# A change to a kernel

A Trainium2 kernel in Tile for eight cores. Each change is traced through the code before it is run; then its result is given, and at the end why.

## The inputs

From the reference program:

~~~python
D_MODEL = 1024
BATCH = 1
SEQ = 256
DEPTH = 2
N_EVEN = (DEPTH + 1) // 2
N_ODD = DEPTH // 2
EPS = 1e-6
CHUNK = 128
A_WIDTH = D_MODEL // 2
A_HEADS = 8
A_HEAD_DIM = A_WIDTH // A_HEADS
B_WIDTH = D_MODEL // 2
POOL_WINDOWS = (2, 4, 8, 16)
B_GROUPS = len(POOL_WINDOWS)
B_GROUP_DIM = B_WIDTH // B_GROUPS
IN_E = 2 * A_WIDTH + B_WIDTH
MIX_E = A_WIDTH + B_WIDTH
C_WIDTH = D_MODEL
CONV_K = 31
D_FF_DENSE = 2816
N_EXPERTS = 8
TOP_K = 2
D_FF_EXPERT = 3584
kernel_name = "hybrid_gmlp_pool_conformer_moe_trunk"
_drawn_inputs = setup_float32
def setup_float32(seed: int = 0) -> dict:
    key = jax.random.key(0)
    ks = iter(jax.random.split(key, 40))
    f32 = jnp.float32
    def nrm(shape, fan_in):
        return jax.random.normal(next(ks), shape, f32) * (fan_in ** -0.5)
    def gain(shape):
        return 1.0 + 0.05 * jax.random.normal(next(ks), shape, f32)
    def bias(shape):
        return 0.02 * jax.random.normal(next(ks), shape, f32)
    tri = jnp.tril(jnp.ones((CHUNK, CHUNK), f32))
    return {
        "x": jax.random.normal(next(ks), (BATCH, SEQ, D_MODEL), f32),
        "norm_mix_e": gain((N_EVEN, D_MODEL)),
        "w_in_e": nrm((N_EVEN, D_MODEL, IN_E), D_MODEL),
        "sgu_norm": gain((N_EVEN, A_WIDTH)),
        "w_spatial": nrm((N_EVEN, A_HEADS, CHUNK, CHUNK), CHUNK) * tri,
        "b_spatial": gain((N_EVEN, A_HEADS, CHUNK)),
        "w_pool": nrm((N_EVEN, B_GROUPS, B_GROUP_DIM, B_GROUP_DIM), B_GROUP_DIM),
        "pool_scale": gain((N_EVEN, B_WIDTH)),
        "w_out_e": nrm((N_EVEN, MIX_E, D_MODEL), MIX_E),
        "norm_ffn_e": gain((N_EVEN, D_MODEL)),
        "w_gate_d": nrm((N_EVEN, D_MODEL, D_FF_DENSE), D_MODEL),
        "w_up_d": nrm((N_EVEN, D_MODEL, D_FF_DENSE), D_MODEL),
        "w_down_d": nrm((N_EVEN, D_FF_DENSE, D_MODEL), D_FF_DENSE),
        "norm_mix_o": gain((N_ODD, D_MODEL)),
        "w_pw1": nrm((N_ODD, D_MODEL, 2 * C_WIDTH), D_MODEL),
        "b_pw1": bias((N_ODD, 2 * C_WIDTH)),
        "w_dw": nrm((N_ODD, CONV_K, C_WIDTH), CONV_K),
        "b_dw": bias((N_ODD, C_WIDTH)),
        "ln_g": gain((N_ODD, C_WIDTH)),
        "ln_b": bias((N_ODD, C_WIDTH)),
        "w_pw2": nrm((N_ODD, C_WIDTH, D_MODEL), C_WIDTH),
        "b_pw2": bias((N_ODD, D_MODEL)),
        "norm_ffn_o": gain((N_ODD, D_MODEL)),
        "w_router": nrm((N_ODD, D_MODEL, N_EXPERTS), D_MODEL),
        "w_gate_x": nrm((N_ODD, N_EXPERTS, D_MODEL, D_FF_EXPERT), D_MODEL),
        "w_up_x": nrm((N_ODD, N_EXPERTS, D_MODEL, D_FF_EXPERT), D_MODEL),
        "w_down_x": nrm((N_ODD, N_EXPERTS, D_FF_EXPERT, D_MODEL), D_FF_EXPERT),
        "norm_final": gain((D_MODEL,)),
    }
def setup_float32(seed=0):
    import zlib
    import numpy as np
    out = dict(_drawn_inputs(seed))
    spreads = {}
    factors = {'sgu_norm': 2.767, 'ln_b': 4.752, 'b_pw2': 4.061}
    for name, (base, spread) in spreads.items():
        noise = np.random.default_rng([zlib.crc32(name.encode()), seed]).standard_normal(out[name].shape)
        drawn = base * np.exp(spread * noise) if base else spread * noise
        out[name] = __import__('jax').numpy.asarray(drawn.astype(out[name].dtype))
    for name, factor in factors.items():
        out[name] = (out[name] * factor).astype(out[name].dtype)
    return out
def setup_inputs():
    return {k: jnp.asarray(v).astype(jnp.bfloat16) for k, v in setup_float32(0).items()}
~~~

## The kernel

This version passes the check below.

~~~python
import numpy as np
import ml_dtypes
from concourse import mybir
import concourse.bass as bass
BF = mybir.dt.bfloat16
F32 = mybir.dt.float32
I32 = mybir.dt.int32
FH = mybir.dt.float16
ALU = mybir.AluOpType
ACT = mybir.ActivationFunctionType
AX = mybir.AxisListType
ALL8 = ("core_a", "core_b", "hbm")
GROUPS = [list(range(8))]
EPS = 1e-6
WINDOWS = (2, 4, 8, 16)
def input_shard_spec():
    return {
        "sgu_norm": (None, ALL8),
        "w_spatial": (None, ALL8, None, None),
        "b_spatial": (None, ALL8, None),
        "w_out_e": (None, None, ALL8),
        "w_gate_d": (None, None, ALL8),
        "w_up_d": (None, None, ALL8),
        "w_down_d": (None, ALL8, None),
        "w_dw": (None, None, ALL8),
        "b_dw": (None, ALL8),
        "ln_g": (None, ALL8),
        "ln_b": (None, ALL8),
        "w_pw2": (None, None, ALL8),
        "b_pw2": (None, ALL8),
        "w_router": (None, ALL8, None),
        "w_gate_x": (None, ALL8, None, None),
        "w_up_x": (None, ALL8, None, None),
        "w_down_x": (None, ALL8, None, None),
    }
def _tables():
    s = np.arange(256)[:, None]
    t = np.arange(256)[None, :]
    ident = np.eye(128, dtype=np.float32)
    tri = (np.arange(128)[:, None] < np.arange(128)[None, :]).astype(np.float32)
    iota = np.broadcast_to(np.arange(128, dtype=np.float32)[None, :], (128, 128))
    rows = []
    for r in range(8):
        win = WINDOWS[r // 2]
        cnt = np.minimum(t + 1, win).astype(np.float32)
        m = ((s <= t) & (s > t - win)).astype(np.float32) / cnt - np.eye(256, dtype=np.float32)
        rows.append(np.concatenate([m[:128, :128], m[:128, 128:], m[128:, 128:], ident, tri, iota], axis=1))
    tab = np.concatenate(rows, axis=0).astype(np.float16)
    hot = np.zeros((8, 128, 8), np.float32)
    for r in range(8):
        hot[r, :, r] = 1.0
    return tab, hot.reshape(8 * 128, 8)
def kernel(tc, ins, outs):
    nc = tc.nc
    out = outs[0]
    tab_np, hot_np = _tables()
    tab = nc.inline_tensor(tab_np, name="ktab")
    hot = nc.inline_tensor(hot_np, name="khot")
    kid = nc.inline_tensor(np.eye(128, dtype=np.float32).astype(ml_dtypes.bfloat16), name="kid")
    pid = nc.partition_id()
    pools = [
        tc.sbuf_pool(name="sb", bufs=1),
        tc.sbuf_pool(name="wring", bufs=13),
        tc.psum_pool(name="ps", bufs=5),
        tc.psum_pool(name="pt", bufs=2),
        tc.psum_pool(name="pw", bufs=1),
    ]
    sb, ring, psp, ptp, pwp = [p.__enter__() for p in pools]
    BIG = {"esel", "xt", "xT", "ev1", "ev2", "yp", "rsb", "ev4", "ev5", "ht", "yo", "rsx", "fr", "ot"}
    TMP = {"xm2", "rsB", "tgs", "tvs", "rB1D", "rB2D", "rBlD", "mrBD", "h2b", "h2bg", "xsg", "rB1", "rB2", "rBl", "mrB", "hs1", "hs2", "t1_0", "t1_1", "t1_2", "t2", "tg", "tv", "th1", "xc", "mu", "mu2", "var", "rsl", "xm", "h3q", "h4", "h4q"}
    def S(shape, dt, name):
        if name in BIG:
            return sb.tile(shape, dt, name=name, tag="big", bufs=7)
        if name in TMP:
            return sb.tile(shape, dt, name=name, tag="tmp", bufs=9)
        return sb.tile(shape, dt, name=name)
    def PS(name="ps"):
        return psp.tile([128, 512], F32, name="ps")
    def PT(dt=BF):
        return ptp.tile([128, 1024], dt, name="pt")
    sync, act, pool, dve, pe = nc.sync, nc.scalar, nc.gpsimd, nc.vector, nc.tensor
    CAP = 96
    wz = S([128, 512], BF, "wz")
    dve.memset(wz[:], 0.0)
    ones = S([128, 128], BF, "ones")
    dve.memset(ones[:], 1.0)
    onesF = S([128, 1], F32, "onesF")
    dve.memset(onesF[:], 1.0)
    ident = S([128, 128], BF, "ident")
    ident = ident[:]
    onesH = S([128, 128], FH, "onesH")
    pool.memset(onesH[:], 1.0)
    onesM = S([128, 1], FH, "onesM")
    pool.memset(onesM[:], 1.0 / 1024.0)
    prime = S([1, 2], F32, "prime")
    act.activation(prime[:, 0:1], onesF[0:1, :], ACT.Gelu_apprx_tanh)
    wps = pwp.tile([128, 512], F32, name="wps")
    pend = [None]
    def mm(*a, **k):
        pend[0] = pe.matmul(*a, **k)
        return pend[0]
    def warm(n):
        with tc.issue_after(pend[0].ins):
            for _ in range(n):
                pe.matmul(wps[:], wz[:, 0:128], wz[:], start=True, stop=True)
    for _ in range(8):
        mm(wps[:], wz[:, 0:128], wz[:], start=True, stop=True)
    x = ins["x"]
    rowA = S([32, 128], BF, "rowA")
    dve.memset(rowA[:], 0.0)
    rows = S([128, 128], BF, "rows")
    dve.memset(rows[:], 0.0)
    R = {}
    rpos = 0
    def addrows(name, ap, n, q=None):
        nonlocal rpos
        (q or sync).dma_start(out=rows[rpos:rpos + n, :], in_=ap if isinstance(ap, bass.AP) else ap[:])
        R[name] = rpos
        rpos += n
    xt = S([128, 2, 1024], BF, "xt")
    sync.dma_start(out=xt[:, 0, :], in_=x[0, 0:128, :])
    act.dma_start(out=xt[:, 1, :], in_=x[0, 128:256, :])
    rowG = S([8, 128], BF, "rowG")
    sync.dma_start(out=ident, in_=kid[:])
    act.dma_start(out=rowG[:], in_=ins["norm_mix_e"][0].rearrange("(k p) -> k p", p=128))
    win = S([128, 8, 192], BF, "win")
    wsrc = ins["w_in_e"][0].rearrange("(k p) n -> p k n", p=128)
    for i, q in ((1, act), (0, sync), (2, sync)):
        q.dma_start(out=win[:, :, i * 64:(i + 1) * 64], in_=wsrc[:, :, bass.ds(pid * 64 + 512 * i, 64)])
    sync.dma_start(out=rowA[8:9, :], in_=ins["b_spatial"][0])
    sync.dma_start(out=rowA[9:13, :], in_=ins["pool_scale"][0].rearrange("(k p) -> k p", p=128))
    sync.dma_start(out=rowA[13:14, :], in_=ins["norm_ffn_e"][:, bass.ds(pid * 128, 128)])
    cst = S([128, 768], FH, "cst")
    sync.dma_start(out=cst[:], in_=tab[bass.ds(pid * 128, 128), :])
    m00, m01, m11 = cst[:, 0:128], cst[:, 128:256], cst[:, 256:384]
    tri, iota = cst[:, 512:640], cst[:, 640:768]
    wsp = S([128, 128], BF, "wsp")
    sync.dma_start(out=wsp[:], in_=ins["w_spatial"][0, 0])
    gB = S([128, 64], BF, "gB")
    sync.dma_start(out=gB[:], in_=ins["sgu_norm"][0, :].partition_broadcast(128))
    wpl = S([128, 4, 128], BF, "wpl")
    sync.dma_start(out=wpl[:], in_=ins["w_pool"][0].rearrange("g c d -> c g d"))
    wob = S([128, 4, 128], BF, "wob")
    wo = ins["w_out_e"][0]
    sync.dma_start(out=wob[:], in_=wo[512:1024, :].rearrange("(g p) n -> p g n", p=128))
    woA = S([128, 8, 128], FH, "woA")
    woa = S([64, 8, 128], BF, "woa")
    sync.dma_start(out=woa[:], in_=wo[0:512, :].rearrange("(r p) n -> p r n", p=64))
    xs = S([128, 2, 128], BF, "xs")
    sync.dma_start(out=xs[:], in_=x[0].rearrange("(c p) d -> p c d", p=128)[:, :, bass.ds(pid * 128, 128)])
    wgu = [ring.tile([128, 8, 352], BF, name="wblk") for _ in range(2)]
    def vecs(src, n, name):
        ptr = PT()
        pend[0] = pe.transpose(ptr[:, 0:n], src[0:n, :], ident[0:n, 0:n])
        v = S([128, n], F32, name)
        dve.tensor_copy(v[:], ptr[:, 0:n])
        return v
    vG = vecs(rowG, 8, "vG")
    todo = []
    todo.append(lambda: sync.dma_start(out=wgu[0][:], in_=ins["w_gate_d"][0].rearrange("(k p) n -> p k n", p=128)))
    todo.append(lambda: sync.dma_start(out=wgu[1][:], in_=ins["w_up_d"][0].rearrange("(k p) n -> p k n", p=128)))
    gsrc = ins["w_gate_x"][0, 0].rearrange("(k p) f -> p k f", p=128)
    usrc = ins["w_up_x"][0, 0].rearrange("(k p) f -> p k f", p=128)
    dsrc = ins["w_down_x"][0, 0].rearrange("(k p) d -> p k d", p=128)
    gblk, ublk, dblk = [], [], []
    def xload(kind, f, hh):
        def go():
            lst = gblk if kind == "g" else ublk
            if hh == 0:
                lst.append(ring.tile([128, 8, 512], BF, name="wblk"))
            src = gsrc if kind == "g" else usrc
            return sync.dma_start(out=lst[f][:, hh * 4:hh * 4 + 4, :], in_=src[:, hh * 4:hh * 4 + 4, f * 512:(f + 1) * 512])
        return go
    def dload(h, k0, n):
        def go():
            if k0 % 8 == 0:
                dblk.append(ring.tile([128, 8, 512], BF, name="wblk"))
            t = dblk[h * 4 + k0 // 8]
            return sync.dma_start(out=t[:, k0 % 8:k0 % 8 + n, :], in_=dsrc[:, k0:k0 + n, h * 512:(h + 1) * 512])
        return go
    xq = [xload(kk, f, hh) for f in range(7) for kk in ("g", "u") for hh in range(2)]
    xq += [dload(0, k0, 4) for k0 in range(0, 28, 4)]
    xq += [dload(1, k0, 4) for k0 in range(0, 24, 4)] + [dload(1, 24, 2), dload(1, 26, 2)]
    def release(fns, gate):
        for fn in fns:
            d = fn()
            tc.add_manual_dep(d.ins, gate.ins.name, mybir.DependencyInfo(mybir.DependencyClass.Sync, mybir.DependencyReason.DATA), reason="pace")
    def bulk(n, gate):
        release(xq[:n], gate)
        del xq[:n]
    def rsq(v, name):
        y = S([128, 2], F32, name + "y")
        dve.tensor_scalar(y[:].bitcast(I32), v[:].bitcast(I32), -0.5, 1597463007.0, ALU.mult, ALU.add)
        hv = S([128, 2], F32, name + "h")
        dve.tensor_scalar(hv[:], v[:], -0.5, None, ALU.mult)
        for it in range(2):
            t = S([128, 2], F32, f"{name}t{it}")
            yn = S([128, 2], F32, f"{name}n{it}")
            for c in range(2):
                dve.tensor_scalar(t[:, c:c + 1], y[:, c:c + 1], y[:, c:c + 1], hv[:, c:c + 1], ALU.mult, ALU.mult)
            for c in range(2):
                dve.tensor_scalar(yn[:, c:c + 1], t[:, c:c + 1], 1.5, y[:, c:c + 1], ALU.add, ALU.mult)
            y = yn
        return y
    def rs_of(ss, name, scale):
        v = S([128, 2], F32, name + "v")
        dve.tensor_scalar(v[:], ss, scale, EPS, ALU.mult, ALU.add)
        return rsq(v, name)
    def bcast(col, name, pout=None, off=0):
        D = S([128, 2, 128], FH, name + "D")
        for c in range(2):
            dve.tensor_scalar(D[:, c, :], ident, col[:, c:c + 1], None, ALU.mult)
        p = pout if pout is not None else PS()
        for c in range(2):
            mm(p[:, off + c * 128:off + (c + 1) * 128], onesH[:], D[:, c, :], start=True, stop=True)
        return p
    xT = S([128, 8, 256], FH, "xT")
    for k4 in range(2):
        p = PT()
        for k in range(4):
            for c in range(2):
                pend[0] = pe.transpose(p[:, k * 256 + c * 128:k * 256 + (c + 1) * 128], xt[:, c, (k4 * 4 + k) * 128:(k4 * 4 + k + 1) * 128], ident)
        for k in range(4):
            lastev = dve.tensor_scalar(xT[:, k4 * 4 + k, :], p[:, k * 256:(k + 1) * 256], vG[:, k4 * 4 + k:k4 * 4 + k + 1], None, ALU.mult)
    ssx = S([128, 2], F32, "ssx")
    junk = S([128, 1024], BF, "junk")
    junk2 = S([128, 128], BF, "junk2")
    for c in range(2):
        act.activation(junk[:], xt[:, c, :], ACT.Square, scale=1.0 / 32.0, accum_out=ssx[:, c:c + 1])
    rsg = tc.issue_after(lastev.ins)
    rsg.__enter__()
    rs0 = rs_of(ssx[:], "rs0", 1.0)
    identH = S([128, 128], FH, "identH")
    dve.tensor_copy(identH[:], ident)
    identH = identH[:]
    rsg.__exit__(None, None, None)
    uv = S([128, 2, 128], F32, "uv")
    z = S([128, 2, 64], FH, "z")
    ssv = S([128, 2], F32, "ssv")
    for c in range(2):
        p = PS()
        for k in range(8):
            mm(p[:, 0:192], xT[:, k, c * 128:(c + 1) * 128], win[:, k, :], start=(k == 0), stop=(k == 7))
        act.activation(uv[:, c, :], p[:, 0:128], ACT.Gelu_apprx_tanh, scale=rs0[:, c:c + 1])
        dve.tensor_scalar(z[:, c, :], p[:, 128:192], rs0[:, c:c + 1], None, ALU.mult)
        last_ssv = dve.scalar_tensor_tensor(junk2[:, c * 64:(c + 1) * 64], uv[:, c, 64:128], 1.0 / 512.0, uv[:, c, 64:128], ALU.mult, ALU.mult, accum_out=ssv[:, c:c + 1])
    def cast1(dst, src, pattern="R p f -> S p R f", a2a=False, extra=None, after=None):
        douts = [dst] + ([extra[0]] if extra else [])
        with tc.collective(replica_groups=GROUPS, shared_outs=douts, sems=len(douts)) as cc:
            kw = {"rearrange": "R p S f -> S p R f"} if a2a else {"repeat": pattern}
            inc = cc.remote_dma_broadcast_einops(dst, src, remote_sem=cc.sems[0], **kw)
            if extra:
                inc2 = cc.remote_dma_broadcast_einops(extra[0], extra[1], remote_sem=cc.sems[1], repeat="R p f -> S p R f")
            cc.wait_inc(cc.sems[0], inc, acquire=[dst])
            if extra:
                cc.wait_inc(cc.sems[1], inc2, acquire=[extra[0]])
    act.activation(prime[:, 1:2], uv[0:1, 1, 0:1], ACT.Silu)
    vA = vecs(rowA, 32, "vA")
    svall = S([128, 8, 2], F32, "svall")
    cast1(svall[:], ssv[:])
    g_sv = last_ssv
    release(todo, g_sv)
    warm(3)
    ab = S([128, 2, 128], FH, "ab")
    pp = PS()
    mm(pp[:, 0:64], m00, z[:, 0, :], start=True, stop=True)
    mm(pp[:, 64:128], m01, z[:, 0, :], start=True, stop=False)
    mm(pp[:, 64:128], m11, z[:, 1, :], start=False, stop=True)
    warm(4)
    dve.tensor_copy(ab[:, :, 64:128], pp[:, 0:128].rearrange("p (c f) -> p c f", c=2))
    wsm = S([128, 128], BF, "wsm")
    pool.affine_select(out=wsm[:], in_=wsp[:], pattern=[[-1, 128]], compare_op=ALU.is_ge, fill=0.0, base=0, channel_multiplier=1)
    ptr = PT()
    pe.transpose(ptr[:, 0:128], wsm[:], ident)
    wspT = S([128, 128], BF, "wspT")
    dve.tensor_copy(wspT[:], ptr[:, 0:128])
    wobs = S([128, 4, 128], FH, "wobs")
    wplT = S([128, 4, 128], BF, "wplT")
    ptr = PT()
    for g in range(4):
        pe.transpose(ptr[:, g * 128:(g + 1) * 128], wpl[:, g, :], ident)
        act.activation(wobs[:, g, :], wob[:, g, :], ACT.Copy, scale=vA[:, 9 + g:10 + g])
    act.copy(wplT[:].rearrange("p g c -> p (g c)"), ptr[:, 0:512])
    for half in range(2):
        p = PS()
        for j in range(4):
            r = half * 4 + j
            g, h = r // 2, r % 2
            mm(p[64:128, j * 128:(j + 1) * 128], wplT[:, g, h * 64:(h + 1) * 64], wobs[:, g, :], start=True, stop=True)
        act.copy(woA[64:128, half * 4:half * 4 + 4, :].rearrange("p r n -> p (r n)"), p[64:128, :])
    warm(3)
    svs = S([128, 2], F32, "svs")
    dve.tensor_reduce(svs[:], svall[:].rearrange("p r c -> p c r"), axis=AX.X, op=ALU.add)
    rsv = rs_of(svs[:], "rsv", 1.0)
    vn = S([128, 2, 64], FH, "vn")
    pm = PS()
    for c in range(2):
        dve.scalar_tensor_tensor(vn[:, c, :], uv[:, c, 64:128], rsv[:, c:c + 1], gB[:], ALU.mult, ALU.mult)
        mm(pm[:, c * 64:(c + 1) * 64], wspT[:], vn[:, c, :], start=True, stop=True)
    for c in range(2):
        dve.scalar_tensor_tensor(ab[:, c, 0:64], pm[:, c * 64:(c + 1) * 64], vA[:, 8:9], uv[:, c, 0:64], ALU.add, ALU.mult)
    act.copy(woA[0:64].rearrange("p r n -> p (r n)"), woa[:].rearrange("p r n -> p (r n)"))
    abT = S([128, 256], FH, "abT")
    ptr = PT(FH)
    for c in range(2):
        pe.transpose(ptr[:, c * 128:(c + 1) * 128], ab[:, c, :], identH)
    g1 = dve.tensor_copy(abT[:], ptr[:, 0:256])
    ev1 = S([128, 8, 256], FH, "ev1")
    cast1(ev1[:], abT[:])
    xsT = S([128, 256], F32, "xsT")
    xsg = S([128, 256], F32, "xsg")
    with tc.issue_after(g1.ins):
        with tc.issue_after(pend[0].ins):
            ptr = PT()
            for c in range(2):
                pe.transpose(ptr[:, c * 128:(c + 1) * 128], xs[:, c, :], ident)
            dve.tensor_copy(xsT[:], ptr[:, 0:256])
            dve.tensor_scalar(xsg[:], ptr[:, 0:256], vA[:, 13:14], None, ALU.mult)
    warm(5)
    def ld(out_, in_):
        return lambda: sync.dma_start(out=out_, in_=in_)
    rl = []
    def lrow(name, ap, n):
        nonlocal rpos
        rl.append(ld(rows[rpos:rpos + n, :], ap if isinstance(ap, bass.AP) else ap[:]))
        R[name] = rpos
        rpos += n
    rpos = 0
    lrow("gmown", ins["norm_mix_o"][:, bass.ds(pid * 128, 128)], 1)
    lrow("b1", ins["b_pw1"][0].rearrange("(h n) -> h n", h=2)[:, bass.ds(pid * 128, 128)], 2)
    lrow("wdw", ins["w_dw"][0], 31)
    lrow("gfown", ins["norm_ffn_o"][:, bass.ds(pid * 128, 128)], 1)
    lrow("bdw", ins["b_dw"], 1)
    lrow("lng", ins["ln_g"], 1)
    lrow("lnb", ins["ln_b"], 1)
    lrow("bp2", ins["b_pw2"], 1)
    wd = ring.tile([128, 3, 1024], BF, name="wblk")
    wp1 = S([128, 8, 256], BF, "wp1")
    w1src = ins["w_pw1"][0].rearrange("(k p) n -> p k n", p=128)
    wp2 = S([128, 8, 128], BF, "wp2")
    wr = S([128, 8], BF, "wr")
    hotT = S([128, 8], F32, "hotT")
    gfB = S([128, 2, 64], BF, "gfB")
    release(rl, g1)
    p = PS()
    for r in range(8):
        mm(p[:, 0:256], woA[:, r, :], ev1[:, r, :], start=(r == 0), stop=(r == 7))
    h1 = S([128, 256], F32, "h1")
    hb1 = S([128, 256], FH, "hb1")
    dve.scalar_tensor_tensor(hb1[:], p[:, 0:256], vA[:, 13:14], xsg[:], ALU.mult, ALU.add)
    g2h = dve.tensor_tensor(h1[:], p[:, 0:256], xsT[:], ALU.add)
    def own_ss(src, name):
        q = S([128, 256], BF, "hs" + name)
        act.activation(q[:], src, ACT.Square)
        pl = PS()
        for c in range(2):
            mm(pl[:, c:c + 1], q[:, c * 128:(c + 1) * 128], ones[:, 0:1], start=True, stop=True)
        ss = S([128, 2], F32, "ss" + name)
        return ss, act.copy(ss[:], pl[:, 0:2])
    ss1, g2 = own_ss(h1[:], "1")
    ev2 = S([128, 8, 256], FH, "ev2")
    sa1 = S([128, 8, 2], F32, "sa1")
    cast1(ev2[:], hb1[:], extra=(sa1[:], ss1[:]))
    warm(5)
    release([ld(wd[:, 0:2, :], ins["w_down_d"][0, 0:256, :].rearrange("(k p) n -> p k n", p=128)),
             ld(wd[0:96, 2, :], ins["w_down_d"][0, 256:352, :]),
             ld(wp1[:, :, 0:128], w1src[:, :, bass.ds(pid * 128, 128)]),
             ld(wp1[:, :, 128:256], w1src[:, :, bass.ds(pid * 128 + 1024, 128)]),
             ld(wp2[:], ins["w_pw2"][0].rearrange("(k p) n -> p k n", p=128)),
             ld(wr[:], ins["w_router"][0]),
             ld(hotT[:], hot[bass.ds(pid * 128, 128), :]),
             ld(gfB[:], ins["norm_final"][:].rearrange("(h n) -> h n", h=2)[:, bass.ds(pid * 64, 64)].partition_broadcast(128))], g2)
    bulk(3, g2)
    diag = S([128, 31, 128], BF, "diag")
    h1g = S([128, 256], F32, "hs2")
    hb1g = S([128, 1], F32, "hb1g")
    hbd = S([128, 31], F32, "hbd")
    with tc.issue_after(g2h.ins), tc.issue_after(pend[0].ins):
        vec = vecs(rows, 64, "vec")
        def V(name, k=0):
            i = R[name] + k
            return vec[:, i:i + 1]
        dve.tensor_scalar(h1g[:], h1[:], V("gmown"), None, ALU.mult)
        dve.tensor_scalar(hb1g[:], V("b1", 1), 0.5, None, ALU.mult)
        last = dve.tensor_scalar(hbd[:], vec[:, R["wdw"]:R["wdw"] + 31], 0.5, None, ALU.mult)
    def rstd_small(sa, name):
        st = S([128, 2], F32, name + "t")
        first = dve.tensor_reduce(st[:], sa[:].rearrange("p r c -> p c r"), axis=AX.X, op=ALU.add)
        return rs_of(st[:], name + "r", 1.0 / 1024.0), first
    actT = S([128, 3, 256], FH, "actT")
    rs1, first1 = rstd_small(sa1, "rB1")
    with tc.issue_after(g2.ins):
        for k in range(15, 20):
            act.activation(diag[:, k, :], ident, ACT.Copy, scale=hbd[:, k:k + 1])
    for k in range(15):
        dg = pool.tensor_scalar(diag[:, k, :], ident, hbd[:, k:k + 1], None, ALU.mult)
        if k == 0:
            tc.add_manual_dep(dg.ins, first1.ins.name, mybir.DependencyInfo(mybir.DependencyClass.Sync, mybir.DependencyReason.DATA), reason="pace")
    rB1 = S([128, 256], F32, "rB1")
    for f in range(3):
        fs = 128 if f < 2 else 96
        p = PS()
        for part in range(2):
            for k in range(8):
                o = f * 128
                mm(p[0:fs, part * 256:(part + 1) * 256], wgu[part][:, k, o:o + fs], ev2[:, k, :], start=(k == 0), stop=(k == 7))
            if f == 1 and part == 0:
                with tc.issue_after(pend[0].ins):
                    pb1 = bcast(rs1, "rB1")
                act.copy(rB1[:], pb1[:, 0:256])
                fl0()
        def fl(f=f, p=p, fs=fs):
            t1 = S([128, 256], F32, f"t1_{f}")
            dve.tensor_tensor(t1[0:fs], p[0:fs, 0:256], rB1[0:fs], ALU.mult)
            s1 = S([128, 256], FH, f"s1_{f}")
            act.activation(s1[0:fs], t1[0:fs], ACT.Silu)
            dve.tensor_tensor(actT[0:fs, f, :], p[0:fs, 256:512], s1[0:fs], ALU.mult)
        if f == 0:
            fl0 = fl
        else:
            fl()
    yp = S([128, 8, 256], FH, "yp")
    pd = [PS() for _ in range(4)]
    for q in pd:
        mm(q[:], wz[:, 0:128], wz[:], start=True, stop=False, skip_group_check=True)
    for f in range(3):
        fs = 128 if f < 2 else 96
        for dt in range(8):
            mm(pd[dt // 2][:, (dt % 2) * 256:(dt % 2 + 1) * 256], wd[0:fs, f, dt * 128:(dt + 1) * 128], actT[0:fs, f, :], start=False, stop=(f == 2), skip_group_check=True)
    for d2 in range(4):
        if d2 % 2 == 0:
            g3d = dve.tensor_copy(yp[:, d2 * 2:d2 * 2 + 2, :].rearrange("p a t -> p (a t)"), pd[d2][:])
        else:
            g3 = act.copy(yp[:, d2 * 2:d2 * 2 + 2, :].rearrange("p a t -> p (a t)"), pd[d2][:])
    rsb = S([128, 8, 256], FH, "rsb")
    ev4 = S([128, 8, 256], FH, "ev4")
    sa2 = S([128, 8, 2], F32, "sa2")
    ccm = tc.collective(replica_groups=GROUPS, shared_outs=[rsb[:], ev4[:], sa2[:]], sems=3)
    cc = ccm.__enter__()
    i1 = cc.remote_dma_broadcast_einops(rsb[:], yp[:], remote_sem=cc.sems[0], rearrange="R p S f -> S p R f")
    cc.wait_inc(cc.sems[0], i1, acquire=[rsb[:]])
    warm(9)
    bulk(2, g3)
    with tc.issue_after(g3d.ins):
        pass
    with tc.issue_after(g3.ins):
        for k in range(20, 31):
            act.activation(diag[:, k, :], ident, ACT.Copy, scale=hbd[:, k:k + 1])
    p = PS()
    for r in range(8):
        mm(p[:, 0:256], ident, rsb[:, r, :], start=(r == 0), stop=(r == 7))
    t2 = S([128, 256], F32, "t2")
    dve.tensor_tensor(t2[:], p[:, 0:256], rB1[:], ALU.mult)
    h2 = S([128, 256], F32, "h2")
    hb2 = S([128, 256], FH, "hb2")
    dve.scalar_tensor_tensor(hb2[:], t2[:], V("gmown"), h1g[:], ALU.mult, ALU.add)
    g4h = dve.tensor_tensor(h2[:], t2[:], h1[:], ALU.add)
    ss2, g4 = own_ss(h2[:], "2")
    i1 = cc.remote_dma_broadcast_einops(ev4[:], hb2[:], remote_sem=cc.sems[1], repeat="R p f -> S p R f")
    i2 = cc.remote_dma_broadcast_einops(sa2[:], ss2[:], remote_sem=cc.sems[2], repeat="R p f -> S p R f")
    cc.wait_inc(cc.sems[1], i1, acquire=[ev4[:]])
    cc.wait_inc(cc.sems[2], i2, acquire=[sa2[:]])
    warm(4)
    h2b = S([128, 256], F32, "h2b")
    h2bg = S([128, 256], F32, "h2bg")
    with tc.issue_after(g4h.ins):
        dve.tensor_scalar(h2b[:], h2[:], V("bp2"), None, ALU.add)
        dve.tensor_scalar(h2bg[:], h2b[:], V("gfown"), None, ALU.mult)
    bulk(7, g4)
    ccm.__exit__(None, None, None)
    pga, pva = PS(), PS()
    for part in (1, 0):
        for k in range(8):
            mm((pga if part else pva)[:, 0:256], wp1[:, k, part * 128:(part + 1) * 128], ev4[:, k, :], start=(k == 0), stop=(k == 7))
    rs2, _ = rstd_small(sa2, "rB2")
    rB2 = bcast(rs2, "rB2")[:, 0:256]
    tg = S([128, 256], F32, "tg")
    tgs = S([128, 256], F32, "tgs")
    tvs = S([128, 256], F32, "tvs")
    act.copy(tgs[:], pga[:, 0:256])
    act.copy(tvs[:], pva[:, 0:256])
    dve.tensor_tensor(tg[:], tgs[:], rB2, ALU.mult)
    th = S([128, 256], FH, "th")
    act.activation(th[:], tg[:], ACT.Tanh, bias=hb1g[:], scale=0.5)
    tv = S([128, 256], F32, "tv")
    dve.tensor_tensor(tv[:], tvs[:], rB2, ALU.mult)
    dve.tensor_scalar(tv[:], tv[:], V("b1"), None, ALU.add)
    xp = S([128, 288], FH, "xp")
    dve.memset(xp[:, 0:30], 0.0)
    dve.scalar_tensor_tensor(xp[:, 30:286], th[:], 1.0, tv[:], ALU.add, ALU.mult)
    p = PS()
    for k in range(31):
        mm(p[:, 0:256], diag[:, k, :], xp[:, k:k + 256], start=(k == 0), stop=(k == 30))
    xc = S([128, 256], F32, "xc")
    xs1 = S([128, 256], FH, "xs1")
    xs2 = S([128, 256], FH, "xs2")
    dve.tensor_scalar(xs1[:], p[:, 0:256], V("bdw"), None, ALU.add)
    act.activation(xs2[:], p[:, 0:256], ACT.Square, bias=V("bdw"))
    pl = PS()
    for j in range(4):
        mm(pl[:, j:j + 1], (xs1 if j < 2 else xs2)[:, (j % 2) * 128:(j % 2 + 1) * 128], onesM[:], start=True, stop=True)
    stm = S([128, 4], F32, "stm")
    g5 = dve.tensor_copy(stm[:], pl[:, 0:4])
    stall = S([128, 8, 4], F32, "stall")
    ev5 = S([128, 8, 256], FH, "ev5")
    ht = S([128, 8, 2, 128], FH, "ht")
    lgr = S([128, 8, 2, 9], F32, "lgr")
    ccm = tc.collective(replica_groups=GROUPS, shared_outs=[stall[:], ev5[:], ht[:], lgr[:]], sems=4)
    cc = ccm.__enter__()
    i1 = cc.remote_dma_broadcast_einops(stall[:], stm[:], remote_sem=cc.sems[0], repeat="R p f -> S p R f")
    cc.wait_inc(cc.sems[0], i1, acquire=[stall[:]])
    warm(9)
    bulk(3, g5)
    act.activation(xc[:], p[:, 0:256], ACT.Identity, bias=V("bdw"))
    sts = S([128, 4], F32, "sts")
    dve.tensor_reduce(sts[:], stall[:].rearrange("p r c -> p c r"), axis=AX.X, op=ALU.add)
    mu2 = S([128, 2], F32, "mu2")
    mu = sts[:, 0:2]
    dve.tensor_tensor(mu2[:], mu, mu, ALU.mult)
    var = S([128, 2], F32, "var")
    dve.tensor_tensor(var[:], sts[:, 2:4], mu2[:], ALU.subtract)
    dve.tensor_scalar(var[:], var[:], 0.0, EPS, ALU.max, ALU.add)
    Dm = S([128, 2, 128], FH, "mrBD")
    for c in range(2):
        act.activation(Dm[:, c, :], ident, ACT.Copy, scale=sts[:, c:c + 1])
    pb = PS()
    for c in range(2):
        mm(pb[:, c * 128:(c + 1) * 128], onesH[:], Dm[:, c, :], start=True, stop=True)
    warm(3)
    rl_ = rsq(var, "rsl")
    xcm = S([128, 256], F32, "xm")
    dve.tensor_tensor(xcm[:], xc[:], pb[:, 0:256], ALU.subtract)
    Dr = S([128, 2, 128], FH, "rBlD")
    dve.tensor_scalar(Dr[:, 0, :], ident, rl_[:, 0:1], None, ALU.mult)
    dve.tensor_scalar(Dr[:, 1, :], ident, rl_[:, 1:2], None, ALU.mult)
    pb2 = PS()
    for c in range(2):
        mm(pb2[:, c * 128:(c + 1) * 128], onesH[:], Dr[:, c, :], start=True, stop=True)
    xm = S([128, 256], F32, "xm2")
    dve.tensor_tensor(xm[:], xcm[:], pb2[:, 0:256], ALU.mult)
    sl = S([128, 256], FH, "sl")
    g6 = act.activation(sl[:], xm[:], ACT.Silu, bias=V("lnb"), scale=V("lng"))
    i1 = cc.remote_dma_broadcast_einops(ev5[:], sl[:], remote_sem=cc.sems[1], repeat="R p f -> S p R f")
    cc.wait_inc(cc.sems[1], i1, acquire=[ev5[:]])
    warm(8)
    bulk(2, g6)
    p = PS()
    for r in range(8):
        mm(p[:, 0:256], wp2[:, r, :], ev5[:, r, :], start=(r == 0), stop=(r == 7))
    h3 = S([128, 256], F32, "h3")
    hb3 = S([128, 256], FH, "hb3")
    dve.scalar_tensor_tensor(hb3[:], p[:, 0:256], V("gfown"), h2bg[:], ALU.mult, ALU.add)
    dve.tensor_tensor(h3[:], p[:, 0:256], h2b[:], ALU.add)
    h3q = S([128, 256], BF, "h3q")
    act.activation(h3q[:], h3[:], ACT.Square)
    pay = S([128, 2, 128], FH, "pay")
    payl = S([128, 2, 9], F32, "payl")
    ptr = PT(FH)
    pl = PS()
    for c in range(2):
        pend[0] = pe.transpose(ptr[:, c * 128:(c + 1) * 128], hb3[:, c * 128:(c + 1) * 128], identH)
    with tc.issue_after(pend[0].ins):
        for c in range(2):
            mm(pl[:, c * 16:c * 16 + 8], hb3[:, c * 128:(c + 1) * 128], wr[:], start=True, stop=True)
    with tc.issue_after(pend[0].ins):
        for c in range(2):
            mm(pl[:, c * 16 + 8:c * 16 + 9], h3q[:, c * 128:(c + 1) * 128], ones[:, 0:1], start=True, stop=True)
    dve.tensor_copy(pay[:].rearrange("p c d -> p (c d)"), ptr[:, 0:256])
    g7 = act.copy(payl[:], pl[:, 0:32].rearrange("p (c e) -> p c e", c=2)[:, :, 0:9])
    i1 = cc.remote_dma_broadcast_einops(lgr[:].rearrange("p r c e -> p r (c e)"), payl[:].rearrange("p c e -> p (c e)"), remote_sem=cc.sems[2], repeat="R p f -> S p R f")
    i2 = cc.remote_dma_broadcast_einops(ht[:].rearrange("p r c d -> p r (c d)"), pay[:].rearrange("p c d -> p (c d)"), remote_sem=cc.sems[3], repeat="R p f -> S p R f")
    cc.wait_inc(cc.sems[2], i1, acquire=[lgr[:]])
    cc.wait_inc(cc.sems[3], i2, acquire=[ht[:]])
    ccm.__exit__(None, None, None)
    warm(5)
    bulk(len(xq), g7)
    L = S([128, 2, 9], F32, "L")
    dve.tensor_reduce(L[:], lgr[:].rearrange("p r c e -> p c e r"), axis=AX.X, op=ALU.add)
    m8 = S([128, 2, 8], F32, "m8")
    le3 = S([128, 2, 8], F32, "le3")
    le = S([128, 2], F32, "le")
    for c in range(2):
        dve.max(m8[:, c, :], L[:, c, 0:8])
        dve.scalar_tensor_tensor(le3[:, c, :], L[:, c, 0:8], 1.0, hotT[:], ALU.mult, ALU.mult, accum_out=le[:, c:c + 1])
    msk = S([128, 2], F32, "msk")
    mskb = S([128, 2], BF, "mskb")
    is1 = S([128, 2], F32, "is1")
    dve.tensor_tensor(mskb[:], le[:], m8[:, :, 1], ALU.is_ge)
    lmsk = dve.tensor_tensor(msk[:], le[:], m8[:, :, 1], ALU.is_ge)
    pq = PS()
    mm(pq[:, 0:1], tri, mskb[:, 0:1], start=True, stop=True)
    mm(pq[:, 1:2], tri, mskb[:, 1:2], start=True, stop=False)
    mm(pq[:, 1:2], ones[:], mskb[:, 0:1], start=False, stop=True)
    pos = S([128, 2], F32, "pos")
    dve.tensor_copy(pos[:], pq[:, 0:2])
    G = S([128, 2, CAP], FH, "G")
    for c in range(2):
        lG = dve.tensor_scalar(G[:, c, :], iota[:, 0:CAP], pos[:, c:c + 1], msk[:, c:c + 1], ALU.is_equal, ALU.mult)
    xg = S([128, 8, CAP], FH, "xg")
    for r2 in range(2):
        p = PS()
        for j in range(4):
            r = r2 * 4 + j
            for c in range(2):
                mm(p[:, j * CAP:(j + 1) * CAP], ht[:, r, c, :], G[:, c, :], start=(c == 0), stop=(c == 1))
        if r2 == 0:
            lxg = dve.tensor_copy(xg[:, 0:4, :].rearrange("p r s -> p (r s)"), p[:, 0:4 * CAP])
        else:
            act.copy(xg[:, 4:8, :].rearrange("p r s -> p (r s)"), p[:, 0:4 * CAP])
    with tc.issue_after(lxg.ins):
        rs3 = rs_of(L[:, :, 8], "rs3", 1.0 / 1024.0)
        rsw = S([128, 2, 128], FH, "rsw")
        for c in range(2):
            lrw = dve.tensor_scalar(rsw[:, c, :], onesH[:], rs3[:, c:c + 1], None, ALU.mult)
        prs = PS()
        for c in range(2):
            mm(prs[:, 0:CAP], rsw[:, c, :], G[:, c, :], start=(c == 0), stop=(c == 1))
        rsB = S([128, 2, CAP], F32, "rsB")
        dve.tensor_copy(rsB[:, 0, :], prs[:, 0:CAP])
        lrB = dve.tensor_copy(rsB[:, 1, :], prs[:, 0:CAP])
    gat = tc.issue_after(lrB.ins)
    gat.__enter__()
    dve.tensor_tensor(is1[:], le[:], m8[:, :, 0], ALU.is_ge)
    dl = S([128, 2], F32, "dl")
    dve.tensor_tensor(dl[:], m8[:, :, 0], m8[:, :, 1], ALU.subtract)
    dve.tensor_tensor(dl[:], dl[:], rs3[:], ALU.mult)
    tht = S([128, 2], F32, "tht")
    act.activation(tht[:], dl[:], ACT.Tanh, scale=0.5)
    gt = S([128, 2], F32, "gt")
    dve.tensor_scalar(gt[:], tht[:], -0.5, 0.5, ALU.mult, ALU.add)
    dve.tensor_tensor(gt[:], gt[:], msk[:], ALU.mult)
    dve.tensor_tensor(is1[:], is1[:], tht[:], ALU.mult)
    dve.tensor_tensor(gt[:], gt[:], is1[:], ALU.add)
    dve.tensor_tensor(gt[:], gt[:], rs3[:], ALU.mult)
    Gw = S([128, 2, CAP], FH, "Gw")
    for c in range(2):
        dve.tensor_scalar(Gw[:, c, :], iota[:, 0:CAP], pos[:, c:c + 1], gt[:, c:c + 1], ALU.is_equal, ALU.mult)
    St = S([CAP, 256], FH, "St")
    ptr = PT(FH)
    for c in range(2):
        pe.transpose(ptr[0:CAP, c * 128:(c + 1) * 128], Gw[:, c, :], identH)
    dve.tensor_copy(St[:], ptr[0:CAP, 0:256])
    h3b = S([128, 256], FH, "h3b")
    dve.tensor_copy(h3b[:], h3[:])
    esel = S([128, 8, 128], FH, "esel")
    for r in range(8):
        ei = pool.tensor_scalar(esel[:, r, :], ident, hotT[:, r:r + 1], None, ALU.mult)
        if r == 0:
            tc.add_manual_dep(ei.ins, lrB.ins.name, mybir.DependencyInfo(mybir.DependencyClass.Sync, mybir.DependencyReason.DATA), reason="pace")
    gat.__exit__(None, None, None)
    aT = S([128, 28, CAP], FH, "aT")
    for f in range(7):
        for i2 in range(2):
            p = PS()
            for j in range(2):
                for part, blk in ((0, gblk[f]), (1, ublk[f])):
                    o = part * 2 * CAP + j * CAP
                    for k in range(8):
                        fo = (i2 * 2 + j) * 128
                        mm(p[:, o:o + CAP], blk[:, k, fo:fo + 128], xg[:, k, :], start=(k == 0), stop=(k == 7))
            sl2 = sb.tile([128, 2 * CAP], FH, name="sl2", bufs=3)
            tg2 = sb.tile([128, 2 * CAP], F32, name="tg2", bufs=3)
            dve.tensor_tensor(tg2[:], p[:, 0:2 * CAP], rsB[:].rearrange("p a s -> p (a s)"), ALU.mult)
            act.activation(sl2[:], tg2[:], ACT.Silu)
            ft = f * 4 + i2 * 2
            dve.tensor_tensor(aT[:, ft:ft + 2, :].rearrange("p a t -> p (a t)"), p[:, 2 * CAP:4 * CAP], sl2[:], ALU.mult)
    rsxt = S([128, 2, 8, 128], FH, "rsx")
    rsx = [rsxt[:, h] for h in range(2)]
    frt = S([128, 2, 8, 2, 64], FH, "fr")
    fr = [frt[:, h] for h in range(2)]
    yot = S([128, 2, 8, 2, 64], FH, "yo")
    fsr = S([128, 8, 4], F32, "fsr")
    fpay = [S([128, 2, 64], FH, f"fpay{h}") for h in range(2)]
    fst = S([128, 4], F32, "fst")
    ccm = tc.collective(replica_groups=GROUPS, shared_outs=[rsx[0], rsx[1], fr[0], fr[1], fsr[:]], sems=5)
    cc = ccm.__enter__()
    def tail(h, ysb):
        yo = yot[:, h]
        for c in range(2):
            p = PS()
            mm(p[:], h3b[:, c * 128:(c + 1) * 128], esel[:, h * 4:h * 4 + 4, :].rearrange("p r d -> p (r d)"), start=True, stop=False)
            mm(p[:], St[:, c * 128:(c + 1) * 128], ysb[:], start=False, stop=True)
            dst, src = yo[:, :, c, :], p[:].rearrange("p (r d) -> p r d", r=8)
            if c == 0:
                dve.tensor_copy(dst, src)
            else:
                act.copy(dst, src)
        i = cc.remote_dma_broadcast_einops(rsx[h], yo.rearrange("p r c d -> p r (c d)"), remote_sem=cc.sems[h], rearrange="R p S f -> S p R f")
        cc.wait_inc(cc.sems[h], i, acquire=[rsx[h]])
    def tail2(h):
        p = PS()
        for r in range(8):
            mm(p[:, 0:128], ident, rsx[h][:, r, :], start=(r == 0), stop=(r == 7))
        pv = p[:, 0:128].rearrange("p (c d) -> p c d", c=2)
        for c in range(2):
            act.activation(junk[:, (h * 2 + c) * 64:(h * 2 + c + 1) * 64], pv[:, c, :], ACT.Square, accum_out=fst[:, h * 2 + c:h * 2 + c + 1])
        dve.tensor_tensor(fpay[h][:], pv, gfB[:, h:h + 1, :].broadcast_to([128, 2, 64]), ALU.mult)
        if h == 1:
            ist = cc.remote_dma_broadcast_einops(fsr[:], fst[:], remote_sem=cc.sems[4], repeat="R p f -> S p R f")
        i = cc.remote_dma_broadcast_einops(fr[h].rearrange("p r c d -> p r (c d)"), fpay[h][:].rearrange("p c d -> p (c d)"), remote_sem=cc.sems[2 + h], repeat="R p f -> S p R f")
        if h == 1:
            cc.wait_inc(cc.sems[4], ist, acquire=[fsr[:]])
        return i
    ya = PS()
    mm(ya[:], wz[:, 0:128], wz[:], start=True, stop=False, skip_group_check=True)
    for ft in range(28):
        for dt in range(4):
            mm(ya[:, dt * CAP:(dt + 1) * CAP], dblk[ft // 8][:, ft % 8, dt * 128:(dt + 1) * 128], aT[:, ft, :], start=False, stop=(ft == 27), skip_group_check=True)
    yT = S([128, 4, CAP], FH, "yT")
    dve.tensor_copy(yT[:].rearrange("p a s -> p (a s)"), ya[:, 0:4 * CAP])
    ptr = PT(FH)
    for dt in range(4):
        pend[0] = pe.transpose(ptr[0:CAP, dt * 128:(dt + 1) * 128], yT[:, dt, :], identH)
    ysA = S([CAP, 512], FH, "ysA")
    dve.tensor_copy(ysA[:], ptr[0:CAP, 0:512])
    tail(0, ysA)
    yb = PS()
    for ft in range(28):
        mm(yb[0:CAP], aT[:, ft, :], dblk[4 + ft // 8][:, ft % 8, :], start=(ft == 0), stop=(ft == 27))
    ysB = S([CAP, 512], FH, "ysB")
    dve.tensor_copy(ysB[:, 0:256], yb[0:CAP, 0:256])
    act.copy(ysB[:, 256:512], yb[0:CAP, 256:512])
    with tc.issue_after(pend[0].ins):
        i0 = tail2(0)
    tail(1, ysB)
    i1 = tail2(1)
    cc.wait_inc(cc.sems[2], i0, acquire=[fr[0]])
    cc.wait_inc(cc.sems[3], i1, acquire=[fr[1]])
    ccm.__exit__(None, None, None)
    fs_ = S([128, 2], F32, "fs_")
    dve.tensor_reduce(fs_[:], fsr[:].rearrange("p r (h c) -> p c r h", h=2), axis=AX.XY, op=ALU.add)
    fs2 = rs_of(fs_[:], "fs2", 1.0 / 1024.0)
    ot = S([128, 2, 2, 8, 64], BF, "ot")
    for h in range(2):
        dve.tensor_scalar(ot[:, 0, h], fr[h][:, :, 0, :], fs2[:, 0:1], None, ALU.mult)
        act.activation(ot[:, 1, h], fr[h][:, :, 1, :], ACT.Copy, scale=fs2[:, 1:2])
    sync.dma_start(out=out[0, 0:128, :], in_=ot[:, 0].rearrange("p h r d -> p (h r d)"))
    act.dma_start(out=out[0, 128:256, :], in_=ot[:, 1].rearrange("p h r d -> p (h r d)"))
    for p_ in reversed(pools):
        p_.__exit__(None, None, None)
~~~

## The check

Each version is built for the chip and then run in the instruction-level simulator with its race detector on. The run must end, and the outputs must be finite and agree with the reference within bounds. A version can fail by a data race, a semaphore race, a deadlock, NaN or inf, wrong values, a read of memory that it has not written, or a refusal by the build. The simulator fills memory that was never written with NaN and refuses most reads of bytes that still belong to an earlier tile. Tile gives a tile its slot at its first write; tiles of one tag take their slots in the order in which the code first writes them, while other ready work may be reordered; a deadlock over slots is found when the kernel is built.

## Change 1, to the kernel above

~~~diff
--- before.py
+++ after.py
@@ -66,8 +66,8 @@
         tc.psum_pool(name="pw", bufs=1),
     ]
     sb, ring, psp, ptp, pwp = [p.__enter__() for p in pools]
-    BIG = {"esel", "xt", "xT", "ev1", "ev2", "yp", "rsb", "ev4", "ev5", "ht", "yo", "rsx", "fr", "ot"}
-    TMP = {"xm2", "rsB", "tgs", "tvs", "rB1D", "rB2D", "rBlD", "mrBD", "h2b", "h2bg", "xsg", "rB1", "rB2", "rBl", "mrB", "hs1", "hs2", "t1_0", "t1_1", "t1_2", "t2", "tg", "tv", "th1", "xc", "mu", "mu2", "var", "rsl", "xm", "h3q", "h4", "h4q"}
+    BIG = {"junk", "ovf", "wgu2", "wd2", "ys2", "esel", "xt", "xT", "ev1", "ev2", "yp", "rsb", "ev4", "ev5", "ht", "yo", "rsx", "fr", "ot"}
+    TMP = {"junk3", "xg2", "G2", "Gw2", "St2", "rsB2", "tg3", "at3", "xm2", "rsB", "tgs", "tvs", "rB1D", "rB2D", "rBlD", "mrBD", "h2b", "h2bg", "xsg", "rB1", "rB2", "rBl", "mrB", "hs1", "hs2", "t1_0", "t1_1", "t1_2", "t2", "tg", "tv", "th1", "xc", "mu", "mu2", "var", "rsl", "xm", "h3q", "h4", "h4q"}
     def S(shape, dt, name):
         if name in BIG:
             return sb.tile(shape, dt, name=name, tag="big", bufs=7)
@@ -573,7 +573,7 @@
     cc.wait_inc(cc.sems[3], i2, acquire=[ht[:]])
     ccm.__exit__(None, None, None)
     warm(5)
-    bulk(len(xq), g7)
+    bulk(9, g7)
     L = S([128, 2, 9], F32, "L")
     dve.tensor_reduce(L[:], lgr[:].rearrange("p r c e -> p c e r"), axis=AX.X, op=ALU.add)
     m8 = S([128, 2, 8], F32, "m8")
@@ -591,8 +591,11 @@
     mm(pq[:, 0:1], tri, mskb[:, 0:1], start=True, stop=True)
     mm(pq[:, 1:2], tri, mskb[:, 1:2], start=True, stop=False)
     mm(pq[:, 1:2], ones[:], mskb[:, 0:1], start=False, stop=True)
+    mm(pq[:, 4:5], ones[:], mskb[:, 0:1], start=True, stop=False)
+    mm(pq[:, 4:5], ones[:], mskb[:, 1:2], start=False, stop=True)
     pos = S([128, 2], F32, "pos")
     dve.tensor_copy(pos[:], pq[:, 0:2])
+    cnt = S([1, 1], I32, "cnt")
     G = S([128, 2, CAP], FH, "G")
     for c in range(2):
         lG = dve.tensor_scalar(G[:, c, :], iota[:, 0:CAP], pos[:, c:c + 1], msk[:, c:c + 1], ALU.is_equal, ALU.mult)
@@ -607,6 +610,7 @@
             lxg = dve.tensor_copy(xg[:, 0:4, :].rearrange("p r s -> p (r s)"), p[:, 0:4 * CAP])
         else:
             act.copy(xg[:, 4:8, :].rearrange("p r s -> p (r s)"), p[:, 0:4 * CAP])
+    dve.tensor_copy(cnt[:], pq[0:1, 4:5])
     with tc.issue_after(lxg.ins):
         rs3 = rs_of(L[:, :, 8], "rs3", 1.0 / 1024.0)
         rsw = S([128, 2, 128], FH, "rsw")
@@ -648,6 +652,64 @@
         if r == 0:
             tc.add_manual_dep(ei.ins, lrB.ins.name, mybir.DependencyInfo(mybir.DependencyClass.Sync, mybir.DependencyReason.DATA), reason="pace")
     gat.__exit__(None, None, None)
+    ovf = S([128, 2, 1024], FH, "ovf")
+    pool.memset(ovf[:], 0.0)
+    nv = nc.values_load(cnt[:], min_val=0, max_val=256)
+    C2 = 64
+    po2 = S([128, 2], F32, "po2")
+    G2 = S([128, 2, C2], FH, "G2")
+    Gw2 = S([128, 2, C2], FH, "Gw2")
+    xg2 = S([128, 8, C2], FH, "xg2")
+    rsB2 = S([128, C2], F32, "rsB2")
+    St2 = S([C2, 256], FH, "St2")
+    wgu2 = S([128, 2, 8, 128], BF, "wgu2")
+    wd2 = S([128, 1024], BF, "wd2")
+    tg3 = S([128, C2], F32, "tg3")
+    sl3 = S([128, C2], FH, "sl3")
+    at3 = S([128, C2], FH, "at3")
+    ys2 = S([C2, 1024], FH, "ys2")
+    with tc.If(nv > CAP):
+        for base in range(CAP, 256, C2):
+            dve.tensor_scalar(po2[:], pos[:], -float(base), None, ALU.add)
+            for c in range(2):
+                dve.tensor_scalar(G2[:, c, :], iota[:, 0:C2], po2[:, c:c + 1], msk[:, c:c + 1], ALU.is_equal, ALU.mult)
+                dve.tensor_scalar(Gw2[:, c, :], iota[:, 0:C2], po2[:, c:c + 1], gt[:, c:c + 1], ALU.is_equal, ALU.mult)
+            p = PS()
+            for r in range(8):
+                for c in range(2):
+                    mm(p[:, r * C2:(r + 1) * C2], ht[:, r, c, :], G2[:, c, :], start=(c == 0), stop=(c == 1))
+            dve.tensor_copy(xg2[:].rearrange("p r s -> p (r s)"), p[:])
+            p = PS()
+            for c in range(2):
+                mm(p[:, 0:C2], rsw[:, c, :], G2[:, c, :], start=(c == 0), stop=(c == 1))
+            dve.tensor_copy(rsB2[:], p[:, 0:C2])
+            ptr = PT(FH)
+            for c in range(2):
+                pe.transpose(ptr[0:C2, c * 128:(c + 1) * 128], Gw2[:, c, :], identH)
+            dve.tensor_copy(St2[:], ptr[0:C2, 0:256])
+            y0, y1 = PS(), PS()
+            for ft in range(28):
+                sync.dma_start(out=wgu2[:, 0], in_=gsrc[:, :, ft * 128:(ft + 1) * 128])
+                sync.dma_start(out=wgu2[:, 1], in_=usrc[:, :, ft * 128:(ft + 1) * 128])
+                sync.dma_start(out=wd2[:], in_=dsrc[:, ft, :])
+                p = PS()
+                for part in range(2):
+                    for k in range(8):
+                        mm(p[:, part * C2:(part + 1) * C2], wgu2[:, part, k, :], xg2[:, k, :], start=(k == 0), stop=(k == 7))
+                dve.tensor_tensor(tg3[:], p[:, 0:C2], rsB2[:], ALU.mult)
+                act.activation(sl3[:], tg3[:], ACT.Silu)
+                dve.tensor_tensor(at3[:], p[:, C2:2 * C2], sl3[:], ALU.mult)
+                for half, yy in ((0, y0), (1, y1)):
+                    mm(yy[0:C2], at3[:], wd2[:, half * 512:(half + 1) * 512], start=(ft == 0), stop=(ft == 27))
+            dve.tensor_copy(ys2[:, 0:512], y0[0:C2])
+            dve.tensor_copy(ys2[:, 512:1024], y1[0:C2])
+            for c in range(2):
+                for half in range(2):
+                    p = PS()
+                    mm(p[:], St2[:, c * 128:(c + 1) * 128], ys2[:, half * 512:(half + 1) * 512], start=True, stop=True)
+                    o = ovf[:, c, half * 512:(half + 1) * 512]
+                    dve.tensor_tensor(o, p[:], o, ALU.add)
+    bulk(len(xq), g7)
     aT = S([128, 28, CAP], FH, "aT")
     for f in range(7):
         for i2 in range(2):
@@ -679,6 +741,7 @@
         for c in range(2):
             p = PS()
             mm(p[:], h3b[:, c * 128:(c + 1) * 128], esel[:, h * 4:h * 4 + 4, :].rearrange("p r d -> p (r d)"), start=True, stop=False)
+            mm(p[:], identH, ovf[:, c, h * 512:(h + 1) * 512], start=False, stop=False)
             mm(p[:], St[:, c * 128:(c + 1) * 128], ysb[:], start=False, stop=True)
             dst, src = yo[:, :, c, :], p[:].rearrange("p (r d) -> p r d", r=8)
             if c == 0:
@@ -687,13 +750,14 @@
                 act.copy(dst, src)
         i = cc.remote_dma_broadcast_einops(rsx[h], yo.rearrange("p r c d -> p r (c d)"), remote_sem=cc.sems[h], rearrange="R p S f -> S p R f")
         cc.wait_inc(cc.sems[h], i, acquire=[rsx[h]])
+    junk3 = S([128, 256], BF, "junk3")
     def tail2(h):
         p = PS()
         for r in range(8):
             mm(p[:, 0:128], ident, rsx[h][:, r, :], start=(r == 0), stop=(r == 7))
         pv = p[:, 0:128].rearrange("p (c d) -> p c d", c=2)
         for c in range(2):
-            act.activation(junk[:, (h * 2 + c) * 64:(h * 2 + c + 1) * 64], pv[:, c, :], ACT.Square, accum_out=fst[:, h * 2 + c:h * 2 + c + 1])
+            act.activation(junk3[:, (h * 2 + c) * 64:(h * 2 + c + 1) * 64], pv[:, c, :], ACT.Square, accum_out=fst[:, h * 2 + c:h * 2 + c + 1])
         dve.tensor_tensor(fpay[h][:], pv, gfB[:, h:h + 1, :].broadcast_to([128, 2, 64]), ALU.mult)
         if h == 1:
             ist = cc.remote_dma_broadcast_einops(fsr[:], fst[:], remote_sem=cc.sems[4], repeat="R p f -> S p R f")
~~~

### Trace

1. The diff, in order.
 - `BIG` gains `junk`, `ovf`, `wgu2`, `wd2`, `ys2`; `TMP` gains `junk3`, `xg2`, `G2`, `Gw2`, `St2`, `rsB2`, `tg3`, `at3` (and unused names).
 - `bulk(len(xq), g7)` becomes `bulk(9, g7)`; the rest moves behind the new block.
 - Two matmuls add a count into `pq[:, 4:5]`; `cnt` [1,1] int32 receives it after the gather.
 - `ovf` is zeroed; `nv` is loaded; `tc.If(nv > CAP)` holds a three-trip overflow pass.
 - `tail` gets a middle matmul from `ovf`; `tail2` writes `junk3` in place of `junk`.

2. Sizes. A `big` slot is 4096 bytes per partition: `xT` is 8*256*2. `wgu2` is 2*8*128*2 = 4096, `ovf` 2*1024*2 = 4096, `wd2` and `ys2` 2048, `junk` 2048. A `tmp` slot is 1024 bytes (256 fp32); `xg2` is 8*64*2 = 1024 and all others are smaller. No slot grows. `junk` no longer has its own 2048 bytes, while `po2`, `sl3` and `cnt` add little, so the space total does not rise.

3. Does `big` with seven slots deadlock? First writes run `xt, xT, junk, ev1, ev2, yp, rsb`: seven. `ev4` needs one back; `xt` ends with the `junk` squares and transposes, `xT` with the input matmuls, `junk` with the second Square, as `tail2` now names `junk3`. None of these ends waits for `ev4`. Then come `ev5`, `ht`, `esel`, `ovf`. Inside the block the live set is `ht, esel, ovf, wgu2, wd2, ys2`: six of seven. After it `ht, wgu2, wd2, ys2` end. In the tail `esel` and `ovf` live with `rsx, fr, yo`: five. Slots come from a free pool, so `yo` can take any idle slot rather than the one `esel` holds until `tail(1)`. `ot` makes at most six. No cycle appears.

4. Does `tmp` with nine slots deadlock? At the block `rsB` is live until the last `tg2` product. Added are `G2, Gw2, xg2, rsB2, St2, tg3, at3`: eight together. `h2b` and `h2bg` end at `h3` and `hb3`, and `h3q` at its matmul, all earlier. `junk3` is first written in `tail2(0)`, when the seven are gone. It holds columns 0 to (1*2+1+1)*64 = 256, its exact width.

5. The ring. `xq` has 28 gate/up halves, 7 down pieces, then 8: 43. Earlier calls take 3+2+7+3+2 = 17, and `bulk(9, g7)` reaches 26, which is 13 whole tiles, ending with `g` of f=6. With `wgu[0]`, `wgu[1]` and `wd` that makes 16 first writes on 13 slots; those three end with the dense layer, so every load before the block has a slot. The 14th expert tile, `ublk[6]`, needs `gblk[0]` or a neighbour released by the expert matmuls. Would it stand in front of the block on the sync queue? No: it waits for a slot that only the expert matmuls release, and their `ps` tiles come after the block's in the order of first writes. `ublk[6]` and every `dblk` are appended before the loops index them.

6. The count. `mm(pq[:, 4:5], ones[:], mskb[:, 0:1], start=True, ...)` clears the bank's bits. Columns 0 and 1 are finished groups by then, and the Trainium skill (PSUM) says the clear leaves data standing, so `pos` is unharmed. The second matmul adds onto column 4 with its bit set. All ones sum the mask over 128 partitions per chunk, so row 0 holds the whole count, at most 256, matching `max_val=256`. `dve.tensor_copy(cnt[:], pq[0:1, 4:5])` reads PSUM on VectorE, one partition, and converts a whole number. Between `pq` and that copy two more `ps` tiles are opened: three of five banks. `cnt` is written before `values_load` reads it.

7. Inside the block, if taken. `range(96, 256, 64)` gives 96, 160, 224, covering positions through 255. Trip 96: `po2 = pos - 96`, and `G2` matches 0 to 63. The gather fills 8*64 = 512 fp32, one bank, each pair of chunks closed before the next start. `rsw` and `G2` give `rsB2`; the transposes put `Gw2` on 64 partitions. `y0`, `y1` hold two banks through ft 0 to 27 while `p` uses the other three. ft=0 starts, ft=27 stops, and they lie in separate banks, so neither start clears the other's bits. In `p`, part 1 starts after part 0 is closed. ft=13 repeats with reloaded `wgu2` and `wd2`; Tile orders each load behind the preceding readers. The last trip (224) matches at most 32 positions and leaves the other columns zero. `ovf` then takes `p` plus itself: one PSUM and one SBUF input, legal on VectorE.

8. If not taken, is anything read that only the block writes? `ovf` is the only block output read later, and `pool.memset(ovf[:], 0.0)` stands outside in front of it; GpSimd writes SBUF there, which is legal. `G2`, `ys2` and the rest have no reader outside. The tiles are created outside but first written inside, so their accesses stay within one unit.

9. The block changes what `pend[0]` holds, as `mm` runs inside it. Could an `issue_after` then hang on an instruction in the branch? The next `mm` in the `aT` loop replaces it before any `issue_after(pend[0].ins)` is written. `gat` is closed in front of the block, and the earlier collective has exited too, so no open collective spans the branch. The last collective opens after it.

10. The tail. `mm(p[:], identH, ovf[...], start=False, stop=False)` sits between the starting and stopping matmuls: fp16 against fp16, 128 rows by 512 columns, the same output range. The identity passes `ovf` rows to the same tokens; columns `h*512` match those of `ysA`/`ysB`. The bits are set by the first, so it adds zero or the overflow. Values agree with the earlier version when the count is at most 96.

11. Forecast. No certain fault was found. The riskiest new access is the read of `ovf` after a branch that may be skipped, closed by the memset outside it; next is the slot demand, closed by the counts 6 of 7 and 8 of 9. What remains open is how the builder treats tiles first written inside a conditional and a manual dependency reaching back across it. The version is expected to pass.

Verdict before the run: it passes the check (chance of passing: 73 in 100).

### Result

The version passed the check.

## Why change 1 passed

A near version deadlocked:

~~~text
concourse.bass_interp.DeadlockException: Deadlock detected!
Tile wblk_3698 (needed by I-3699, InstDMACopy from kernel.py::172) is waiting for a slot of tag 'wblk' (without tag= or offset=, a tile's tag is its name) of pool 'wring' (bufs=13); all of that tag's slots are held by wblk_420, wblk_423, wblk_605, wblk_653, wblk_656, wblk_659, wblk_781, wblk_784, wblk_842, wblk_881, wblk_884, wblk_887, wblk_890.
Tile G2_1018 (needed by I-1015, BassTileConditionalBlock from kernel.py::659) is waiting for a slot of tag 'tmp' of pool 'sb' (bufs=9); only 1 of that tag's slots is held (by rsB_965), but this control-flow block can't start until as many are free as its body uses.
[cut]
~~~

From that version to this one (the hunks that bear on the fault; 2 others are left out):

~~~diff
--- before.py
+++ after.py
@@ -67,6 +67,6 @@
     ]
     sb, ring, psp, ptp, pwp = [p.__enter__() for p in pools]
-    BIG = {"ovf", "wgu2", "wd2", "ys2", "esel", "xt", "xT", "ev1", "ev2", "yp", "rsb", "ev4", "ev5", "ht", "yo", "rsx", "fr", "ot"}
-    TMP = {"xg2", "G2", "Gw2", "St2", "rsB2", "tg3", "sl3", "at3", "xm2", "rsB", "tgs", "tvs", "rB1D", "rB2D", "rBlD", "mrBD", "h2b", "h2bg", "xsg", "rB1", "rB2", "rBl", "mrB", "hs1", "hs2", "t1_0", "t1_1", "t1_2", "t2", "tg", "tv", "th1", "xc", "mu", "mu2", "var", "rsl", "xm", "h3q", "h4", "h4q"}
+    BIG = {"junk", "ovf", "wgu2", "wd2", "ys2", "esel", "xt", "xT", "ev1", "ev2", "yp", "rsb", "ev4", "ev5", "ht", "yo", "rsx", "fr", "ot"}
+    TMP = {"junk3", "xg2", "G2", "Gw2", "St2", "rsB2", "tg3", "at3", "xm2", "rsB", "tgs", "tvs", "rB1D", "rB2D", "rBlD", "mrBD", "h2b", "h2bg", "xsg", "rB1", "rB2", "rBl", "mrB", "hs1", "hs2", "t1_0", "t1_1", "t1_2", "t2", "tg", "tv", "th1", "xc", "mu", "mu2", "var", "rsl", "xm", "h3q", "h4", "h4q"}
     def S(shape, dt, name):
         if name in BIG:
@@ -657,10 +657,19 @@
     nv = nc.values_load(cnt[:], min_val=0, max_val=256)
     C2 = 64
+    po2 = S([128, 2], F32, "po2")
+    G2 = S([128, 2, C2], FH, "G2")
+    Gw2 = S([128, 2, C2], FH, "Gw2")
+    xg2 = S([128, 8, C2], FH, "xg2")
+    rsB2 = S([128, C2], F32, "rsB2")
+    St2 = S([C2, 256], FH, "St2")
+    wgu2 = S([128, 2, 8, 128], BF, "wgu2")
+    wd2 = S([128, 1024], BF, "wd2")
+    tg3 = S([128, C2], F32, "tg3")
+    sl3 = S([128, C2], FH, "sl3")
+    at3 = S([128, C2], FH, "at3")
+    ys2 = S([C2, 1024], FH, "ys2")
     with tc.If(nv > CAP):
         for base in range(CAP, 256, C2):
-            po2 = S([128, 2], F32, "po2")
             dve.tensor_scalar(po2[:], pos[:], -float(base), None, ALU.add)
-            G2 = S([128, 2, C2], FH, "G2")
-            Gw2 = S([128, 2, C2], FH, "Gw2")
             for c in range(2):
                 dve.tensor_scalar(G2[:, c, :], iota[:, 0:C2], po2[:, c:c + 1], msk[:, c:c + 1], ALU.is_equal, ALU.mult)
@@ -670,22 +679,17 @@
                 for c in range(2):
                     mm(p[:, r * C2:(r + 1) * C2], ht[:, r, c, :], G2[:, c, :], start=(c == 0), stop=(c == 1))
-            xg2 = S([128, 8, C2], FH, "xg2")
             dve.tensor_copy(xg2[:].rearrange("p r s -> p (r s)"), p[:])
             p = PS()
             for c in range(2):
                 mm(p[:, 0:C2], rsw[:, c, :], G2[:, c, :], start=(c == 0), stop=(c == 1))
-            rsB2 = S([128, C2], F32, "rsB2")
             dve.tensor_copy(rsB2[:], p[:, 0:C2])
             ptr = PT(FH)
             for c in range(2):
                 pe.transpose(ptr[0:C2, c * 128:(c + 1) * 128], Gw2[:, c, :], identH)
-            St2 = S([C2, 256], FH, "St2")
             dve.tensor_copy(St2[:], ptr[0:C2, 0:256])
             y0, y1 = PS(), PS()
             for ft in range(28):
-                wgu2 = S([128, 2, 8, 128], BF, "wgu2")
                 sync.dma_start(out=wgu2[:, 0], in_=gsrc[:, :, ft * 128:(ft + 1) * 128])
                 sync.dma_start(out=wgu2[:, 1], in_=usrc[:, :, ft * 128:(ft + 1) * 128])
-                wd2 = S([128, 1024], BF, "wd2")
                 sync.dma_start(out=wd2[:], in_=dsrc[:, ft, :])
                 p = PS()
@@ -693,13 +697,9 @@
                     for k in range(8):
                         mm(p[:, part * C2:(part + 1) * C2], wgu2[:, part, k, :], xg2[:, k, :], start=(k == 0), stop=(k == 7))
-                tg3 = S([128, C2], F32, "tg3")
                 dve.tensor_tensor(tg3[:], p[:, 0:C2], rsB2[:], ALU.mult)
-                sl3 = S([128, C2], FH, "sl3")
                 act.activation(sl3[:], tg3[:], ACT.Silu)
-                at3 = S([128, C2], FH, "at3")
                 dve.tensor_tensor(at3[:], p[:, C2:2 * C2], sl3[:], ALU.mult)
                 for half, yy in ((0, y0), (1, y1)):
                     mm(yy[0:C2], at3[:], wd2[:, half * 512:(half + 1) * 512], start=(ft == 0), stop=(ft == 27))
-            ys2 = S([C2, 1024], FH, "ys2")
             dve.tensor_copy(ys2[:, 0:512], y0[0:C2])
             dve.tensor_copy(ys2[:, 512:1024], y1[0:C2])
~~~

The place nearest to breaking is the tag `tmp` (`bufs=9`) at `with tc.If(nv > CAP):`. The deciding rule comes from the near version's message: the block "can't start until as many are free as its body uses". Only `rsB_965` is held, so eight slots are free.

Here seven `tmp` tiles are created once in front of the branch (`G2`, `Gw2`, `xg2`, `rsB2`, `St2`, `tg3`, `at3`) and rewritten on each trip. Seven fit in eight. `big` needs `wgu2`, `wd2` and `ys2` beside `ht`, `esel` and `ovf`: six of seven.

The near version made the tiles inside the loops: 5 + 28*3 = 89 `tmp` tiles per trip, 267 over three trips. Its eight names counted once would just have fitted, so the repeated creations raised the demand. How the builder counts them is not printed. Hoisting the `S(...)` lines removes this. Moving `sl3` out of `TMP` adds one slot of room; hoisting without that move was not run.

The blocked `wblk` load is likely a consequence. Thirteen slots are held, and expert tiles free only after the `aT` matmuls. Those are written behind the stuck block.

On a chip. No chip run of this version is shown, and a pass in the simulator leaves that open.

The trace in hindsight. The forecast was right. Step 4 decided it: seven hoisted tiles plus `rsB` make eight of nine, matching the single holder `rsB_965` in the message. Step 3's six of seven and step 5's 26 of 43 loads, or 13 whole ring tiles, also recount correctly.

Step 1 is false in one detail: "(and unused names)". The change adds exactly eight names to `TMP`, and each is used.

The pass settles step 11's doubt: tiles first written inside the conditional get their slots, and the manual dependency across it builds. The message gives the rule that step 4 applied without stating it. The run does not show whether the branch was taken, so the overflow arithmetic of step 7 may not have been run.

To carry over. When a Tile conditional block gains tiles of a tag in which other tiles still hold slots at its start, as `rsB` does here in `tmp`, count what its whole body uses beside those tiles against `bufs`; tiles created inside a Python loop are new on each trip, so creating them once in front of the block keeps that count down.
